# Semaphore assignment for the output-store DMAs of the fused matmul and rotary kernel, and the closing wait on those stores

A Trainium2 kernel in Tile, reviewed for correctness before it was run.

## The reference

~~~python
import numpy as np
def setup_inputs():
    batch, seq, hidden, n_heads = (16, 512, 768, 12)
    head_dim = hidden // n_heads
    return {'x': np.random.randn(batch, seq, hidden).astype(np.float32), 'weight': np.random.randn(hidden, hidden).astype(np.float32), 'cos': np.random.randn(seq, head_dim).astype(np.float32), 'sin': np.random.randn(seq, head_dim).astype(np.float32), 'n_heads': n_heads}
def reference(x: np.ndarray, weight: np.ndarray, cos: np.ndarray, sin: np.ndarray, n_heads: int) -> np.ndarray:
    batch, seq, hidden = x.shape
    head_dim = hidden // n_heads
    y = np.matmul(x, weight)
    y = y.reshape(batch, seq, n_heads, head_dim)
    y1, y2 = (y[..., :head_dim // 2].copy(), y[..., head_dim // 2:].copy())
    cos_exp = cos[np.newaxis, :, np.newaxis, :].copy()
    sin_exp = sin[np.newaxis, :, np.newaxis, :].copy()
    cos1, cos2 = (cos_exp[..., :head_dim // 2].copy(), cos_exp[..., head_dim // 2:].copy())
    sin1, sin2 = (sin_exp[..., :head_dim // 2].copy(), sin_exp[..., head_dim // 2:].copy())
    out1 = y1 * cos1 - y2 * sin1
    out2 = y2 * cos2 + y1 * sin2
    out = np.concatenate([out1, out2], axis=-1)
    return out.reshape(batch, seq, hidden).astype(np.float32)
import numpy as _np_drawn
_drawn = setup_inputs
def setup_inputs():
    _np_drawn.random.seed(54217700)
    return _drawn()
~~~

## The kernel before

This version passed the check below.

~~~python
from contextlib import ExitStack
import numpy as np
import concourse.bass as bass
import concourse.tile as tile
from concourse import mybir
from concourse.bass import ds, ts
from concourse._compat import with_exitstack
FP32 = mybir.dt.float32
FP16 = mybir.dt.float16
MULT = mybir.AluOpType.mult
ADD = mybir.AluOpType.add
class Flow:
    def __init__(self, nc, tc):
        self.nc, self.tc = nc, tc
        self.eng = {
            "pe": nc.tensor, "dve": nc.vector, "act": nc.scalar,
            "pool": nc.gpsimd, "sp": nc.sync,
        }
        self.sems, self.count, self.known = {}, {}, {}
        self.wrote, self.readby = {}, {}
        self.seen = {e: {} for e in self.eng}
    def sem(self, name):
        if name not in self.sems:
            self.sems[name] = self.tc.alloc_semaphore("f_" + name)
            self.count[name] = 0
        return self.sems[name]
    def do(self, e, make, reads=(), writes=(), dma=None, tick=True, after=0):
        need = {}
        for k in reads:
            for s, v in self.wrote.get(k, {}).items():
                need[s] = max(need.get(s, 0), v)
        for k in writes:
            for d in (self.wrote, self.readby):
                for s, v in d.get(k, {}).items():
                    need[s] = max(need.get(s, 0), v)
        if e == "pe":
            need.pop("pe", None)
            if after:
                need["pe"] = after
        waits = self.settle(e, need)
        for s, v in waits[:-1]:
            self.eng[e].wait_ge(self.sem(s), v)
        i = make(self.eng[e])
        if waits:
            s, v = waits[-1]
            i.wait_op(self.sem(s), v, "sem-ge")
        name, step = (dma, 16) if dma else (e, 1)
        self.sem(name)
        at = self.count[name] + step
        if tick or dma:
            i.then_inc(self.sems[name], step)
            self.count[name] = at
            self.known[name, at] = dict(self.seen[e])
        for k in reads:
            d = self.readby.setdefault(k, {})
            d[name] = max(d.get(name, 0), at)
        for k in writes:
            self.wrote[k] = {name: at}
            self.readby[k] = {}
        return i
    def settle(self, e, need):
        seen = self.seen[e]
        left = [(s, v) for s, v in need.items() if seen.get(s, 0) < v]
        out = []
        for s, v in left:
            if any(
                (t, u) != (s, v) and self.known.get((t, u), {}).get(s, 0) >= v
                for t, u in left
            ):
                continue
            out.append((s, v))
        for s, v in left:
            seen[s] = max(seen.get(s, 0), v)
            for t, u in self.known.get((s, v), {}).items():
                seen[t] = max(seen.get(t, 0), u)
        return out
    def finish(self, e, keys):
        need = {}
        for k in keys:
            for d in (self.wrote, self.readby):
                for s, v in d.get(k, {}).items():
                    need[s] = max(need.get(s, 0), v)
        for s, v in self.settle(e, need):
            self.eng[e].wait_ge(self.sem(s), v)
@with_exitstack
def kernel_body(
    ctx: ExitStack,
    tc: tile.TileContext,
    x: bass.AP,
    weight: bass.AP,
    cos: bass.AP,
    sin: bass.AP,
    n_heads: int,
    out: bass.AP,
):
    ctx.enter_context(tc.tile_critical(no_gpsimd_drain=True))
    nc = tc.nc
    f = Flow(nc, tc)
    do = f.do
    P = nc.NUM_PARTITIONS
    B, S, H = x.shape
    NH = int(n_heads)
    D = H // NH
    HD = D // 2
    R = 32
    NQ = P // R
    NT = H // (2 * P)
    SB = S // P
    QB = 4
    NG = B * SB // QB
    NTILE = QB * NG
    CHUNKS = [(t, e) for t in range(NT) for e in range(2)]
    LAST = NG - 1
    BLOCKS = {}
    for g in range(4, 14):
        BLOCKS[g, 1] = "pool" if g % 2 == 0 and g >= 4 else "sp"
    def sbuf(name, shape, dt):
        return nc.alloc_sbuf_tensor(name, shape, dt).ap()
    NX, NB, NBH, NC, NCP, NXT, NXP, NOV = 10, 3, 3, 5, 2, 8, 4, 5
    ident = sbuf("ident", [P, P], FP16)
    csn = sbuf("csn", [P, 2, SB, D], FP32)
    w_raw = sbuf("w_raw", [P, NT, 2, H], FP32)
    w_sb = sbuf("w_sb", [P, NT, 2, H], FP16)
    xs_b = [sbuf(f"xs{i}", [P, H], FP32) for i in range(NX)]
    xb_b = [sbuf(f"xb{i}", [P, 2 * H], FP32) for i in range(NB)]
    xh_b = [sbuf(f"xh{i}", [P, 2 * H], FP16) for i in range(NBH)]
    xc_b = [sbuf(f"xc{i}", [P, H], FP16) for i in range(NC)]
    xd_b = [sbuf(f"xd{i}", [P, 2 * H], FP16) for i in range(NCP)]
    xt_b = [sbuf(f"xt{i}", [P, NT, 2, P], FP16) for i in range(NXT)]
    xp_b = [sbuf(f"xp{i}", [P, 2 * H], FP16) for i in range(NXP)]
    tq_mem = sbuf("tq", [P, 6144], FP32)
    cold = tq_mem[:, 0:256].bitcast(FP16)
    sin_sb = tq_mem[:, 6144 - SB * D : 6144].rearrange("p (r d) -> p r d", d=D)
    w_flat = w_raw.rearrange("p t e n -> p (t e n)")
    W_HOME = [f"wr{t}{h}" for t, h in CHUNKS]
    def products(at, n, lo, hi):
        mem, base, name = (tq_mem, at, "tq") if at < 6144 else (w_flat, at - 6144, "tw")
        keys = {f"{name}{c // 256}" for j in range(2)
                for c in range(base + j * n + lo, base + j * n + hi, 256)}
        v = mem[:, base : base + 2 * n].rearrange("p (j n) -> p j n", j=2)
        return v[:, :, lo:hi], sorted(keys)
    ident32 = w_flat[:, 3072 : 3072 + P]
    HOMES0, HOMES, HOMESL = (0, 1024, 3072, 4096), (6144, 0, 3072), (0, 1024, 2048, 3072, 4096, 5120)
    ov_b = [sbuf(f"ov{i}", [P, QB * H], FP32) for i in range(NOV)]
    py = nc.alloc_psum_tensor("py", [P, 6 * 512], FP32).ap()
    pt2 = nc.alloc_psum_tensor("pt", [P, 2, 512], FP32).ap()
    pt_b = [pt2[:, i] for i in range(2)]
    HP = P // 2
    def ring(name, n, state={}):
        k = state.get((id(f), name), 0)
        state[id(f), name] = k + 1
        return k % n
    def copy(e, o, i_):
        return lambda eng: (
            eng.copy(out=o, in_=i_) if e == "act" else eng.tensor_copy(out=o, in_=i_)
        )
    def where(i):
        g, s = divmod(i, QB)
        return QB * (g // SB) + s, g % SB
    def pair_of(i):
        return i // QB, (i % QB) // 2
    def is_block(i):
        return pair_of(i) in BLOCKS
    xs, xc, xT = {}, {}, {}
    def load(i, e="sp"):
        b, r = where(i)
        k = ring("xs", NX)
        xs[i] = k
        do(e, lambda eng: eng.dma_start(
            out=xs_b[k], in_=x[b].rearrange("(p r) h -> r p h", r=SB)[r]),
            writes=[f"xs{k}"], dma=f"xs{k}")
    def load_quarter(gh, q):
        g, h = gh
        b, r = where(g * QB + 2 * h)
        e = BLOCKS[gh]
        src = x[b : b + 2].rearrange("b (j a r) (q k) -> r q a (b j) k", r=SB, a=R, q=NQ)
        if q == 0:
            xs[gh] = ring("xh", NBH) if e == "pool" else ring("xb", NB)
        k = xs[gh]
        name = f"xh{k}" if e == "pool" else f"xb{k}"
        buf = xh_b[k] if e == "pool" else xb_b[k]
        dst = buf.rearrange("p (j k) -> p j k", j=2 * NQ)
        do(e, lambda eng: eng.dma_start(out=dst[ts(q, R)], in_=src[r, q]),
           writes=[f"{name}q{q}"], dma=name)
    wv = weight.rearrange("(p t e) n -> t e p n", t=NT, e=2)
    def load_w(c, e="sp"):
        t, h = c
        do(e, lambda eng: eng.dma_start(out=w_raw[:, t, h], in_=wv[t, h]),
           writes=[f"wr{t}{h}"], dma=f"w{t}{h}")
    def cast_w(c, e):
        t, h = c
        do(e, copy(e, w_sb[:, t, h], w_raw[:, t, h]),
           reads=[f"wr{t}{h}"], writes=[f"w{t}{h}"])
    def cast(i, e):
        k = xs[i]
        c = ring("xc", NC)
        xc[i] = c
        do(e, copy(e, xc_b[c].rearrange("p (t m e) -> p t m e", t=NT, e=2),
                   xs_b[k].rearrange("p (m t e) -> p t m e", t=NT, e=2)),
           reads=[f"xs{k}"], writes=[f"xc{c}"])
    def turn(i, e):
        c = xc[i]
        k = ring("pt", 2)
        z = ring("xt", NXT)
        src = xc_b[c].rearrange("p (t m e) -> p t e m", t=NT, e=2)
        pt = pt_b[k].bitcast(FP16)[:, 0:H].rearrange("p (t e m) -> p t e m", t=NT, e=2)
        for t, h in CHUNKS:
            do("pe", lambda eng: eng.transpose(pt[:, t, h, :], src[:, t, h, :], ident),
               reads=[f"xc{c}", "ident"], writes=[f"pt{k}"], tick=(t, h) == CHUNKS[-1])
        do(e, copy(e, xt_b[z], pt), reads=[f"pt{k}"], writes=[f"xt{z}"])
        xT[i] = (lambda t, h: xt_b[z][:, t, h, :], f"xt{z}")
    def turn_rows(i, e):
        c = xc[i]
        z = ring("xt", NXT)
        src = xc_b[c].rearrange("p (t m e) -> p t e m", t=NT, e=2)
        pts = [pt_b[r].bitcast(FP16)[:, 0 : H // 2].rearrange(
            "p (t e m) -> p t e m", t=NT, e=2) for r in range(2)]
        for t, h in CHUNKS:
            for r in range(2):
                rows = ts(r, HP)
                do("pe", lambda eng: eng.transpose(
                    pts[r][:, t, h, :], src[rows, t, h, :], ident[rows, rows]),
                    reads=[f"xc{c}", "ident"], writes=[f"pt{r}"], tick=(t, h) == CHUNKS[-1])
        do(e, copy(e, xt_b[z].rearrange("p t e (r m) -> p r (t e) m", r=2),
                   pt2.bitcast(FP16)[:, :, 0 : H // 2].rearrange("p r (c m) -> p r c m", m=HP)),
           reads=["pt0", "pt1"], writes=[f"xt{z}"])
        xT[i] = (lambda t, h: xt_b[z][:, t, h, :], f"xt{z}")
    def cast_pair(gh, e="act"):
        k = xs[gh]
        c = ring("xd", NCP)
        xc[gh] = c
        do(e, copy(e, xd_b[c].rearrange("p (t j e) -> p t j e", t=NT, e=2),
                   xb_b[k].rearrange("p (j t e) -> p t j e", t=NT, e=2)),
           reads=[f"xb{k}q{q}" for q in range(NQ)], writes=[f"xd{c}"])
    def turn_pair(gh):
        g, h = gh
        z = ring("xp", NXP)
        dst = xp_b[z].bitcast(FP32)
        if BLOCKS[gh] == "pool":
            k = xs[gh]
            src = xh_b[k].bitcast(FP32).rearrange("p (j t) -> p t j", t=NT)
            rd = [f"xh{k}q{q}" for q in range(NQ)]
        else:
            c = xc[gh]
            src, rd = xd_b[c].bitcast(FP32), [f"xd{c}"]
        v = xp_b[z].rearrange("p (t m e) -> p t e m", t=NT, e=2)
        do("dve", lambda eng: eng.transpose(out=dst, in_=src), reads=rd, writes=[f"xp{z}"])
        for s in (0, 1):
            xT[g * QB + 2 * h + s] = (
                lambda t, e, s=s: v[:, t, e, ts(s, P)], f"xp{z}")
    def units(g):
        if g < LAST:
            cut = [2560] if g == LAST - 1 else []
            at = [0, 512, 1536, 2048] + cut + [3072]
            return [(c, z, py[:, c:z], [f"ps{b}" for b in range(c // 512, z // 512)],
                     {(LAST - 1, 1536): "dve", (LAST - 1, 2048): "hold"}.get((g, c), "pool"))
                    for c, z in zip(at, at[1:])]
        u = [(c, c + 512, py[:, c : c + 512], [f"ps{c // 512}"], "pool") for c in (0, 512)]
        for k, e in enumerate(("hold", "pool", "hold", "pool", "pool", "pe", "pool", "dve")):
            b, c = (k + 2) % 8, 1024 + 256 * k
            home = pt_b[b - 6] if 6 <= b else py[:, ts(b, 512)]
            u.append((c, c + 256, home[:, 0:256], [f"pt{b - 6}" if 6 <= b else f"ps{b}"], e))
        return u
    def pieces(g, s):
        out_, lo = [], s * H
        for c0, c1, ps, banks, _ in units(g):
            step = 512 if len(banks) > 1 else c1 - c0
            for k, b in enumerate(banks):
                a, z = max(lo, c0 + k * step), min(lo + H, c0 + (k + 1) * step)
                if a < z:
                    out_.append((a, z, ps[:, a - c0 : z - c0], b))
        return out_
    def mm_piece(i, piece, c, start, stop, tick):
        g, s = divmod(i, QB)
        a, z, ps, bank = piece
        get, key = xT[i]
        t, h = c
        do("pe", lambda eng: eng.matmul(
            ps, get(t, h), w_sb[:, t, h, a - s * H : z - s * H], start=start, stop=stop),
            reads=[key, f"w{t}{h}"], writes=[bank], tick=tick)
    LAG = 1024
    closed = {}
    def walk(pair, r):
        g, h = divmod(pair, 2)
        for bank in ((0, 1, 2) if r == 0 else (2, 0, 1)):
            opens = (r == 0) == (bank < 2)
            lo = h * 1536 + bank * 512
            parts = [(lo, lo + 512)] if bank != 1 else [(lo, lo + 256), (lo + 256, lo + 512)]
            for a, z in parts:
                i = g * QB + a // H
                for c in CHUNKS:
                    yield z - a, (g, i, a, z, r, c, opens,
                                  opens and (a, c) == (lo, CHUNKS[0]),
                                  c == CHUNKS[-1], z == lo + 512)
    def one(g, i, a, z, r, c, opens, start, ends, whole):
        s, rows, (t, h), bank = i % QB, ts(r, HP), c, a // 512
        get, key = xT[i]
        after = closed[g, bank] if not opens and c == CHUNKS[0] else 0
        do("pe", lambda eng: eng.matmul(
            py[:, a:z], get(t, h)[rows], w_sb[rows, t, h, a - s * H : z - s * H],
            start=start, stop=not opens and ends and whole, skip_group_check=True),
            reads=[key, f"w{t}{h}"], writes=[f"ps{bank}"], tick=ends, after=after)
        if ends and whole and opens:
            closed[g, bank] = f.count["pe"]
        if ends and whole and not opens:
            ready.setdefault(g, set()).add(bank)
    ready, roped = {}, set()
    lines = [[], []]
    at = [0, LAG]
    def both(upto):
        while True:
            n = [(at[r], r) for r in (0, 1) if lines[r]]
            if not n or min(n)[0] >= upto:
                return
            r = min(n)[1]
            cols, what = lines[r].pop(0)
            at[r] += cols
            one(*what)
            g = what[0]
            for u in units(g):
                k = g, u[0]
                if k not in roped and {b for b in range(u[0] // 512, u[1] // 512)} <= ready.get(g, set()):
                    roped.add(k)
                    rope(g, u)
    ov_of = {}
    late, after_all, between, tq_of, held = [], [], [], [0], []
    def rope(g, u):
        c0, c1, ps, banks, adder = u
        w, r = c1 - c0, g % SB
        nh = w // D
        if g == LAST and c0 == 0:
            for more in between:
                more()
        whole = 0 < g < LAST - 1 and (g, c0 // 1536) != (LAST - 2, 1)
        if adder == "dve" and g == LAST:
            k = len(late)
            tq, keys = xs_b[k][:, 0 : 2 * w].rearrange("p (j n) -> p j n", j=2), [f"xs{k}"]
        elif 0 < g < LAST:
            lo = c0 % 1536
            if lo == 0:
                tq_of[0] = HOMES[ring("tq", len(HOMES))]
            tq, keys = products(tq_of[0], 1536, lo, lo + w)
            if tq_of[0] >= 6144:
                keys = keys + W_HOME
        elif held:
            tq, keys = products(held[0], 512, 256, 512)
        else:
            homes = HOMESL if g else HOMES0
            home = homes[ring(f"tq{g}", len(homes))]
            if adder == "hold":
                held.append(home)
            tq, keys = products(home, 512, 0, 256) if adder == "hold" else products(home, w, 0, w)
        do("dve", lambda eng: eng.tensor_tensor(
            out=tq.rearrange("p j (h d) -> p j h d", d=D),
            in0=ps.rearrange("p (h d) -> p h d", d=D)
            .unsqueeze(1).broadcast_to((P, 2, nh, D)),
            in1=csn[:, :, r, :].unsqueeze(2).broadcast_to((P, 2, nh, D)),
            op=MULT), reads=banks + ["csn"], writes=keys)
        if g not in ov_of:
            ov_of[g] = ring("ov", NOV)
        o = ov_of[g]
        if whole:
            if c0 % 1536 == 0:
                return
            c0, w = c0 - 512, 1536
            tq, keys = products(tq_of[0], 1536, 0, 1536)
        if adder == "hold":
            return
        if (g, c0) == (LAST - 1, 2560):
            c0, w = 2048, 1024
            tq, keys = products(tq_of[0], 1536, 512, 1536)
        if held and g == LAST:
            c0, w = c0 - 256, 512
            tq, keys = products(held.pop(), 512, 0, 512)
        def add():
            do(adder, lambda eng: eng.tensor_tensor(
                out=ov_b[o][:, ds(c0, w)].rearrange("p (h t d) -> p h t d", t=2, d=HD),
                in0=tq[:, 0].rearrange("p (h t d) -> p h t d", t=2, d=HD),
                in1=tq[:, 1].rearrange("p (h t d) -> p h t d", t=2, d=HD)[:, :, ::-1, :],
                op=ADD), reads=[q for q in keys if q not in W_HOME], writes=[f"ov{o}c{c}" for c in range(c0, c1, 64)])
        def add_pe():
            halves = tq[:, 0], tq[:, 1].rearrange("p (h t d) -> p h t d", t=2, d=HD)[:, :, ::-1, :]
            ps = py[:, 1024 : 1024 + w]
            for j in range(2):
                do("pe", lambda eng: eng.matmul(ps, ident32, halves[j], start=j == 0, stop=j == 1),
                   reads=keys + ["ident32"], writes=["ps2"], tick=j == 1)
            do("act", copy("act", ov_b[o][:, ds(c0, w)], ps), reads=["ps2"],
               writes=[f"ov{o}c{c}" for c in range(c0, c1, 64)])
        if adder == "pe":
            after_all.append(add_pe)
        elif adder == "dve":
            (late if g == LAST else between).append(add)
        else:
            add()
    def store(g, c0, c1, e):
        o = ov_of[g]
        b, r = where(g * QB)
        s0, s1 = c0 // H, -(-c1 // H)
        dst = out.rearrange("b (p r) h -> r p b h", r=SB)[r, :, b + s0 : b + s1]
        src = ov_b[o].rearrange("p (b h) -> p b h", b=QB)[:, s0:s1]
        if (c1 - c0) % H:
            dst = dst[:, 0, c0 - s0 * H : c1 - s0 * H]
            src = src[:, 0, c0 - s0 * H : c1 - s0 * H]
        do(e, lambda eng: eng.dma_start(out=dst, in_=src),
           reads=[f"ov{o}c{c}" for c in range(c0, c1, 64)], dma=f"ov{o}_{c0}")
    do("dve", lambda eng: eng.memset(cold, 0.0), writes=["tq0"])
    do("pool", lambda eng: eng.memset(ident, 0.0), writes=["ident"])
    do("pool", lambda eng: eng.affine_select(
        out=ident, in_=ident, compare_op=mybir.AluOpType.not_equal, fill=1.0,
        base=0, pattern=[[-1, P]], channel_multiplier=1), writes=["ident"])
    order = [0, 1, "w0", 2, "w1", "w2", 3, "w3", "w4", "w5"]
    for k in order:
        if isinstance(k, int):
            load(k)
        else:
            load_w(CHUNKS[int(k[1])])
    do("sp", lambda eng: eng.dma_start(
        out=csn[:, 0], in_=cos.rearrange("(p r) d -> p r d", r=SB)), writes=["cos"], dma="cos")
    do("sp", lambda eng: eng.dma_start(
        out=sin_sb, in_=sin.rearrange("(p r) d -> p r d", r=SB)), writes=["tq23"], dma="sin")
    fetch, quarters = [], []
    soon = [p for p in sorted(BLOCKS) if BLOCKS[p] == "sp"]
    for i in range(QB, NTILE):
        if soon and i >= max(2, soon[0][0] - 1) * QB:
            quarters += [(soon[0], q) for q in (0, 2, 1, 3)]
            soon.pop(0)
        if not is_block(i):
            fetch.append(i)
            if quarters:
                fetch.append(quarters.pop(0))
        elif quarters and quarters[0][0] == pair_of(i):
            fetch.append(quarters.pop(0))
    fetched = [0]
    xs_used, xb_used = [0], [0]
    xs_sent, xb_sent = [4], [0]
    def pump():
        while fetched[0] < len(fetch):
            j = fetch[fetched[0]]
            if isinstance(j, int):
                if xs_sent[0] - xs_used[0] >= NX:
                    return
                load(j)
                xs_sent[0] += 1
            else:
                if j[1] == 0:
                    if xb_sent[0] - xb_used[0] >= NB:
                        return
                    xb_sent[0] += 1
                load_quarter(*j)
            fetched[0] += 1
    WARM = 12
    warmed = [0]
    def warm(k):
        for _ in range(k):
            b = warmed[0] % 6
            do("pe", lambda eng: eng.matmul(
                py[:, ts(b, 512)], cold[:, 0:P], cold, start=True, stop=warmed[0] < WARM - 6),
                reads=["tq0"], writes=[f"ps{b}"], tick=False)
            warmed[0] += 1
    def mm0(i, c):
        last = c == CHUNKS[-1]
        ps = pieces(0, i)
        for p in ps:
            a, z, _, bank = p
            stop = last and (z % 512 == 0)
            mm_piece(i, p, c, False, stop, tick=last or p is ps[-1])
    def castx(i, e):
        cast(i, e)
        xs_used[0] += 1
    U0 = units(0)
    warm(9)
    castx(0, "act")
    turn(0, "dve")
    castx(1, "act")
    warm(3)
    turn(1, "dve")
    castx(2, "act")
    cast_w(CHUNKS[0], "dve")
    for i in (0, 1):
        mm0(i, CHUNKS[0])
    turn(2, "act")
    castx(3, "act")
    for c in CHUNKS[1:3]:
        cast_w(c, "dve")
        for i in (0, 1):
            mm0(i, c)
    for c in CHUNKS[:2]:
        mm0(2, c)
    turn(3, "act")
    mm0(2, CHUNKS[2])
    for c in CHUNKS[3:5]:
        cast_w(c, "dve")
        for i in (0, 1, 2):
            mm0(i, c)
    cast_w(CHUNKS[5], "dve")
    do("dve", lambda eng: eng.tensor_copy(
        out=csn[:, 1, :, 0:HD], in_=sin_sb[:, :, HD:D]), reads=["tq23"], writes=["csn1"])
    do("dve", lambda eng: eng.tensor_scalar_mul(
        out=csn[:, 1, :, HD:D], in0=sin_sb[:, :, 0:HD], scalar1=-1.0),
        reads=["tq23", "csn1", "cos"], writes=["csn"])
    assert not quarters
    pump()
    rows_on = [False]
    state = {"cast": 4, "turn": 4, "bturn": 0, "pool": 0}
    pairs = sorted(BLOCKS)
    pool_pairs = [p for p in pairs if BLOCKS[p] == "pool"]
    def casts(upto, most=NTILE):
        while state["cast"] < min(upto, NTILE) and most > 0:
            most -= 1
            i = state["cast"]
            state["cast"] += 1
            if not is_block(i):
                castx(i, "act")
            elif i % 2 == 0 and BLOCKS[pair_of(i)] == "sp":
                cast_pair(pair_of(i))
                xb_used[0] += 1
            pump()
    def turns(upto, most=NTILE):
        while state["turn"] < min(upto, NTILE) and most > 0:
            i = state["turn"]
            state["turn"] += 1
            if not is_block(i):
                most -= 1
                (turn_rows if rows_on[0] else turn)(i, "act")
    def bturns(upto):
        while state["bturn"] < len(pairs):
            gh = pairs[state["bturn"]]
            if gh[0] * QB + 2 * gh[1] >= upto:
                return
            turn_pair(gh)
            state["bturn"] += 1
    def pool_loads(upto):
        while state["pool"] < len(pool_pairs):
            gh = pool_pairs[state["pool"]]
            if gh[0] * QB + 2 * gh[1] >= upto:
                return
            for q in (0, 2, 1, 3):
                load_quarter(gh, q)
            state["pool"] += 1
    stores = {}
    for g in range(LAST):
        for s in range(QB) if g < LAST - 5 else (0, 2):
            if g < LAST - 5:
                i, n = 3 * QB + QB * g + s, 1
            elif g < LAST - 1:
                i, n = QB * (LAST - 3) + 3 + 2 * (g - LAST + 5) + s // 2, 2
            else:
                i, n = QB * (g + 1) + s, 2
            stores.setdefault(i, []).append(
                (g, s * H, (s + n) * H, "act" if g < LAST - 2 else "sp"))
    C_AHEAD, T_AHEAD, B_AHEAD, P_AHEAD = 5, 3, 4, 20
    ROWS = QB * LAST - 2
    for i in (0, 1):
        mm0(i, CHUNKS[5])
    rope(0, U0[0])
    rope(0, U0[1])
    mm0(2, CHUNKS[5])
    rope(0, U0[2])
    casts(6)
    for c in CHUNKS[:3]:
        mm0(3, c)
    turns(5)
    for c in CHUNKS[3:5]:
        mm0(3, c)
    turns(6)
    mm0(3, CHUNKS[5])
    rope(0, U0[3])
    casts(8)
    for i in range(QB, NTILE):
        g, s = divmod(i, QB)
        us = units(g)
        done_to = (s + 1) * H
        rows_on[0] = QB <= i <= QB * LAST
        if i < ROWS:
            if s % 2 == 0:
                for r in range(2):
                    lines[r].extend(walk(i // 2, r))
            for n in range(1, 4):
                both((i - QB) * 4608 + n * 1536)
                if n == (1 if i > QB else 2):
                    turns(i + T_AHEAD, 1)
        if i == ROWS:
            both(NTILE * 4608)
        for n, p in enumerate(pieces(g, s)) if i >= ROWS else ():
            a, z, _, bank = p
            if n == 1 and i < QB * LAST:
                turns(i + T_AHEAD, 1)
            for c in CHUNKS:
                mm_piece(i, p, c, c == CHUNKS[0], c == CHUNKS[-1],
                         tick=c == CHUNKS[-1])
            for u in us:
                if u[1] == z:
                    rope(g, u)
        bturns(i + B_AHEAD)
        if i == 2 * QB:
            do("pool", lambda eng: eng.tensor_copy(out=ident32, in_=ident),
               reads=["ident"], writes=["ident32", "wr20"])
        turns(i + 1 + (T_AHEAD if i > QB else 2), 1)
        for q in stores.get(i, ()):
            store(*q)
        casts(i + 1 + (C_AHEAD if i > QB else 4), 1 + i % 2)
        pool_loads(i + P_AHEAD)
        if g == LAST:
            if s == 2:
                store(g, 0, H, "sp")
            if s == 3:
                store(g, H, 2 * H, "act")
    nc.gpsimd.drain()
    store(LAST, 2 * H, 2048, "sp")
    store(LAST, 2048, 3 * H, "act")
    for add in after_all + late:
        add()
    store(LAST, 3 * H, 3 * H + 256, "act")
    store(LAST, 3 * H + 256, 4 * H, "sp")
    f.finish("sp", [f"ov{o}c{c}" for o in range(NOV) for c in range(0, QB * H, 64)])
_INS = ['x', 'weight', 'cos', 'sin', 'n_heads']
_OUTS = [((16, 512, 768), 'float32')]
_NUMBERS = {'n_heads': 12}
def kernel(**inputs):
    import numpy as _np
    import concourse.bacc as _bacc
    import concourse.tile as _tile
    from concourse import mybir as _mybir
    from concourse.bass_utils import run_bass_kernel_spmd as _run
    nc = _bacc.Bacc("TRN2", target_bir_lowering=False, num_devices=1)
    arrays, args = {}, []
    for name in _INS:
        if name in _NUMBERS:
            args.append(_NUMBERS[name])
            continue
        a = _np.ascontiguousarray(inputs[name])
        if a.dtype.kind in "iu":
            a = a.astype(_np.int64)
        arrays[f"in_{name}_dram"] = a
        args.append(nc.dram_tensor(f"in_{name}_dram", a.shape, _mybir.dt.from_np(a.dtype), kind="ExternalInput").ap())
    for i, (shape, dtype) in enumerate(_OUTS):
        dt = _mybir.dt.from_np(_np.dtype(dtype))
        args.append(nc.dram_tensor(f"out_{i}_dram", shape, dt, kind="ExternalOutput").ap())
    with _tile.TileContext(nc) as tc:
        kernel_body(tc, *args)
    r = _run(nc, [arrays], core_ids=[0])
    got = tuple(r.results[0][f"out_{i}_dram"] for i in range(len(_OUTS)))
    return got[0]
~~~

## The change

The kernel multiplies x by the weight, applies the rotary factors and stores the result from five rotating output buffers, with a small `Flow` class generating every semaphore wait. The change gives each output buffer one store semaphore per half (two rows of H columns) in place of one per starting column, which cuts the number of semaphores. The closing wait moves from the sync engine to the scalar engine. It takes the semaphores in the order in which they were last used, so that the oldest stores are waited for first.

~~~diff
--- before.py
+++ after.py
@@ -15,9 +15,9 @@
         self.eng = {
             "pe": nc.tensor, "dve": nc.vector, "act": nc.scalar,
             "pool": nc.gpsimd, "sp": nc.sync,
         }
-        self.sems, self.count, self.known = {}, {}, {}
+        self.sems, self.count, self.known, self.order = {}, {}, {}, {}
         self.wrote, self.readby = {}, {}
         self.seen = {e: {} for e in self.eng}
     def sem(self, name):
         if name not in self.sems:
@@ -45,8 +45,9 @@
             s, v = waits[-1]
             i.wait_op(self.sem(s), v, "sem-ge")
         name, step = (dma, 16) if dma else (e, 1)
         self.sem(name)
+        self.order[name] = len(self.order) + sum(self.count.values())
         at = self.count[name] + step
         if tick or dma:
             i.then_inc(self.sems[name], step)
             self.count[name] = at
@@ -79,9 +80,9 @@
         for k in keys:
             for d in (self.wrote, self.readby):
                 for s, v in d.get(k, {}).items():
                     need[s] = max(need.get(s, 0), v)
-        for s, v in self.settle(e, need):
+        for s, v in sorted(self.settle(e, need), key=lambda q: self.order[q[0]]):
             self.eng[e].wait_ge(self.sem(s), v)
 @with_exitstack
 def kernel_body(
     ctx: ExitStack,
@@ -401,9 +402,9 @@
         if (c1 - c0) % H:
             dst = dst[:, 0, c0 - s0 * H : c1 - s0 * H]
             src = src[:, 0, c0 - s0 * H : c1 - s0 * H]
         do(e, lambda eng: eng.dma_start(out=dst, in_=src),
-           reads=[f"ov{o}c{c}" for c in range(c0, c1, 64)], dma=f"ov{o}_{c0}")
+           reads=[f"ov{o}c{c}" for c in range(c0, c1, 64)], dma=f"ov{o}_{c0 // (2 * H)}")
     do("dve", lambda eng: eng.memset(cold, 0.0), writes=["tq0"])
     do("pool", lambda eng: eng.memset(ident, 0.0), writes=["ident"])
     do("pool", lambda eng: eng.affine_select(
         out=ident, in_=ident, compare_op=mybir.AluOpType.not_equal, fill=1.0,
@@ -611,9 +612,9 @@
     for add in after_all + late:
         add()
     store(LAST, 3 * H, 3 * H + 256, "act")
     store(LAST, 3 * H + 256, 4 * H, "sp")
-    f.finish("sp", [f"ov{o}c{c}" for o in range(NOV) for c in range(0, QB * H, 64)])
+    f.finish("act", [f"ov{o}c{c}" for o in range(NOV) for c in range(0, QB * H, 64)])
 _INS = ['x', 'weight', 'cos', 'sin', 'n_heads']
 _OUTS = [((16, 512, 768), 'float32')]
 _NUMBERS = {'n_heads': 12}
 def kernel(**inputs):
~~~

## The check

The check is the build for the chip, then a run in the instruction-level simulator with its race detector on. The run must end, and the outputs must be finite and agree with the reference within bounds. The ways it can end:

A. it passes
B. a data race: two accesses to the same memory (SBUF, PSUM or DRAM) that nothing orders, a PSUM bank conflict among them
C. a semaphore race: a wait that different increments can meet, or an increment or clear that is not ordered with a wait and can change what the wait sees
D. deadlock or hang: instructions wait on each other for ever, whether the build finds the cycle, the simulator stops, or the run times out
E. NaN or inf turns up in an output or on the way
F. wrong values: finite, but they differ from the reference by more than the check allows
G. a read of memory that was never written or still holds another tile's data, or an access out of bounds
H. the build refuses the kernel: no space, an operand or instruction that the hardware rules do not allow, or a check of the builder such as low-precision accumulation
I. the chip stops the program with an error

## The review, before the run

**Sizes.** NG = 16, LAST = 15, H = 768, NOV = 5, so group g uses buffer g % 5. Groups 0 to 9 store four single rows, with c0 = 0, 768, 1536, 2304. Groups 10 to 14 store two halves. Group 15 stores six pieces. With `dma=f"ov{o}_{c0 // (2 * H)}"`, rows 0 and 1 share `ov{o}_0` and rows 2 and 3 share `ov{o}_1`. Before the change, each of these four stores had its own semaphore.

**Sharing a semaphore among stores in flight.** The two stores of a half are issued from `act`, one tile trip apart. A store only reads its `ov` keys, so it waits for the adds and never for its sibling store. Two DMAs are therefore outstanding on one semaphore. That is sound only if every wait asks for the sum of both. `load_quarter` already shares a semaphore this way, and its consumers read all four quarters. The later reload's partial needs are dropped by `settle`, because the consumer's tick already carries the total.

**Who waits on the store semaphores.** The adds do, through `writes=[f"ov{o}c{c}" ...]`.
- Groups 5 to 12 and the first half of group 13 are `whole`. Each add covers 1536 columns, hence both stores, and waits for the total (32, then 64). Safe.
- Group 13, second half: `(g, c0 // 1536) != (LAST - 2, 1)` makes `whole` false. The unit 1536..2048 is added alone on `pool`. Its buffer is ov3, last stored by group 8.
  - Counts on `ov3_1`: group 3 gives 16 and 32. Group 8 row 2 (i = 46) gives 48, and row 3 (i = 47) gives 64.
  - Keys 1536..2047 belong to row 2 only, so the need is `ov3_1 >= 48`.
  - No earlier instruction waited on `ov3_1` past 32, so no `known` entry dominates the need and the wait is emitted.
  - Row 3's 16 increments are unordered with that wait. They, or a mixture of both DMAs' increments, can bring the count from 32 to 48 while row 2 is still reading ov3.
- Group 14 is never `whole`. Its pool add of 0..512 needs `ov4_0 >= 48` while group 9's row 1 may be adding toward 64. The deferred `dve` add of 1536..2048 needs `ov4_1 >= 48` in the same way.
- Group 15 on ov0: group 10 stored one DMA per half, so 80 is the whole count at that point. Later increments follow pool adds that already waited for 80. Safe.

Issue order on the `act` queue does not rescue the wait at 48. The Trainium skill's page on DMA says completion is not FIFO per issuing engine, and it warns against two in-flight DMAs sharing one semaphore. The old per-column names avoided exactly this.

**Closing wait.** `finish` takes the maximum over all keys, which is each semaphore's final count (112 for `ov0_0`, 144 for `ov0_1`). Every store is covered, and running it on `act` changes nothing in coverage. `self.order` has an entry for every name that can appear in `need`, so the sort cannot raise a KeyError.

**Deadlock.** Totals are reachable, and no wait exceeds the increments issued before it. Safe.

**Data, shapes, PSUM, numerics.** Matmul, transpose, bank and dtype code is untouched. In the likely timing, the stores of groups 8 and 9 finish several trips before reuse, so the values would probably come out right. The objection is to what the wait proves.

**Build.** There are fewer semaphores than before. Using one from both `act` and `sp` already occurred (`ov0_0`).

**Least trusted place:** the `pool` add of group 13 columns 1536..2048, waiting for 48 on `ov3_1`.

Chances: A 12%, B 8%, C 75%, D 1%, E 0.5%, F 1%, G 0.5%, H 1.5%, I 0.5%.

Forecast: C

## The result

The version failed with a semaphore race.

~~~text
SemaphoreRace: Pool (I-2162) waits for semaphore $135 f_ov3_1 >= 48, which can be met by Activation (I-1859) (incremented it to 48) and also by Activation (I-1888) (incremented it to 64): on hardware the wait may pass after either.
~~~

## The repair

A later version passed the same check. Against the failing version:

~~~diff
--- before.py
+++ after.py
@@ -403,7 +403,7 @@
             dst = dst[:, 0, c0 - s0 * H : c1 - s0 * H]
             src = src[:, 0, c0 - s0 * H : c1 - s0 * H]
         do(e, lambda eng: eng.dma_start(out=dst, in_=src),
-           reads=[f"ov{o}c{c}" for c in range(c0, c1, 64)], dma=f"ov{o}_{c0 // (2 * H)}")
+           reads=[f"ov{o}c{c}" for c in range(c0, c1, 64)], dma=f"ov{o}_{c0}")
     do("dve", lambda eng: eng.memset(cold, 0.0), writes=["tq0"])
     do("pool", lambda eng: eng.memset(ident, 0.0), writes=["ident"])
     do("pool", lambda eng: eng.affine_select(
~~~

## Why

The fault is the new semaphore name in `store`: `dma=f"ov{o}_{c0 // (2 * H)}"`. With H = 768, the stores of rows 2 and 3 (c0 = 1536 and 2304) now count on the same semaphore. `Flow` still records waits per 64-column key, so one instruction can ask for the share of just one of the two stores.

**Counting `f_ov3_1`.** Buffer ov3 serves groups 3, 8 and 13, because `ring("ov", NOV)` hands out five buffers in group order.
- Group 3 stores row 2 (count 16) and row 3 (count 32).
- Group 8's add of columns 1536 to 3071 is `whole`, so it waits for 32 before it writes.
- Group 8 stores by `i, n = 3 * QB + QB * g + s, 1`. Row 2 goes out in trip 12 + 32 + 2 = 46 and is recorded at 48. Row 3 goes out in trip 47 and is recorded at 64.

By those counts, the row 2 store is the message's Activation (I-1859) and the row 3 store is Activation (I-1888). Neither waits for the other: a store waits for the adds that wrote its columns, and both read a buffer.

**The wait.** For g = 13 the clause `(g, c0 // 1536) != (LAST - 2, 1)` makes `whole` false in the second half. The unit 1536..2048 is then added alone on `pool`. Its `writes` keys all lie in row 2 (1536..2303), so their `readby` holds 48, and the wait is `f_ov3_1 >= 48`. That is Pool (I-2162).

Starting from 32, either store's 16 increments, or a mixture of both, reach 48. The count does not show that row 2's store has finished reading ov3. This is what the message states.

**The repair.** One line returns to `dma=f"ov{o}_{c0}"`. Row 2 then counts on `ov3_1536` and row 3 on `ov3_2304`. The add waits for 32 on `ov3_1536`, which only row 2's two stores (groups 3 and 8) can supply. Group 13's own store on that name reads the columns of that add, so it comes after the wait. This is a cure: the semaphore now proves the thing waited for.

The other edits, namely `self.order`, the `sorted` in `finish`, and `f.finish("act", ...)`, stay in the version that passed. They have nothing to do with the fault.

**Not settled.** The tool reports one race. By the code, group 14's pool add of 0..512 asks `ov4_0 >= 48` while group 9's row 1 counts toward 64, which is the same pattern; its deferred `dve` add of 1536..2048 looks alike. Neither was reported. Making group 13 alone `whole` would therefore probably not have been enough (not run). Whether any output value was wrong in this run is not shown.

## On a chip

It could do harm: group 13's add may overwrite columns 1536 to 2047 of ov3 while group 8's row 2 store is still reading them, so wrong rows would reach `out` with no error. This rests on the code and on the page "DMA: Bandwidth & Descriptors" of the Trainium skill, which says that completion is not FIFO per issuing engine and that DMAs in flight on one semaphore can meet each other's waits. The stores go out in trips 46 and 47 and the add comes no earlier than trip 52, so it may seldom show; no chip run is shown.

## The review in hindsight

The review was right and named the exact wait, `ov3_1 >= 48`, on the `pool` add of group 13.

The deciding step was to refuse a general verdict on the shared semaphore. It first stated the condition, "That is sound only if every wait asks for the sum of both", and then sorted the adds by whether they cover both rows. Most groups pass, because a `whole` add of 1536 columns spans two rows. The exception `(g, c0 // 1536) != (LAST - 2, 1)` produces a 512-column add that touches row 2 only, and counting increments gave 48 against a total of 64. It also checked that no earlier wait made this one redundant in `settle`.

One step is left untraced: it says group 14's deferred `dve` add needs `ov4_1 >= 48` "in the same way" without following `settle` for that engine, though by the code no earlier `dve` wait covers it. The forecast did not depend on it.

## What to carry to other kernels

When several DMAs are merged onto one semaphore, list every wait on it and check that each one asks for the total of all transfers that may be in flight together. A wait for a part of that total can be met by the wrong transfer, even when one engine issued them in order. Look hardest at edge trips, where an instruction covers a narrower range than in the steady state: there a dependency tracker keyed by range can yield a partial count.
